# A change to a kernel

A Trainium2 kernel in raw Bass. Each change is traced through the code before it is run; then its result is given, and at the end why.

## The inputs

From the reference program:

~~~python
D_MODEL = 1024
BATCH = 1
SEQ = 512
DEPTH = 2
N_MIXERS = 2
N_CONV_LAYERS = (DEPTH + N_MIXERS - 1) // N_MIXERS
N_ATTN_LAYERS = DEPTH // N_MIXERS
NORM_EPS = 1e-6
CONV_WIDTH = 3
HEAD_DIM = 64
HEADS_PER_GROUP = D_MODEL // HEAD_DIM
DILATED_GROUPS = ((128, 1), (512, 4), (2048, 16))
N_ATTN_GROUPS = len(DILATED_GROUPS)
QKV_WIDTH = N_ATTN_GROUPS * 3 * HEADS_PER_GROUP * HEAD_DIM
ROPE_THETA = 10000.0
N_EXPERT_GROUPS = 4
EXPERTS_PER_GROUP = 4
N_EXPERTS = N_EXPERT_GROUPS * EXPERTS_PER_GROUP
FINE_TOP_K = 2
EXPERT_FF = D_MODEL // 2
kernel_name = "hybrid_shortconv_dilated_attn_hmoe"
_drawn_inputs = setup_inputs
def setup_inputs(seed: int = 0) -> dict:
    key = jax.random.key(seed)
    ks = jax.random.split(key, 20)
    f32 = jnp.float32
    nrm = lambda k, shape, s: jax.random.normal(k, shape, f32) * s
    d_s = D_MODEL ** -0.5
    return {
        "x": nrm(ks[0], (BATCH, SEQ, D_MODEL), 1.0),
        "positions": jnp.broadcast_to(jnp.arange(SEQ, dtype=jnp.int32), (BATCH, SEQ)),
        "norm_mix": 1.0 + nrm(ks[1], (DEPTH, D_MODEL), 0.05),
        "norm_ffn": 1.0 + nrm(ks[2], (DEPTH, D_MODEL), 0.05),
        "norm_final": 1.0 + nrm(ks[3], (D_MODEL,), 0.05),
        "conv_w_in": nrm(ks[4], (N_CONV_LAYERS, D_MODEL, 3 * D_MODEL), d_s),
        "conv_w": nrm(ks[5], (N_CONV_LAYERS, CONV_WIDTH, D_MODEL), CONV_WIDTH ** -0.5),
        "conv_w_out": nrm(ks[6], (N_CONV_LAYERS, D_MODEL, D_MODEL), d_s),
        "attn_w_qkv": nrm(ks[7], (N_ATTN_LAYERS, D_MODEL, QKV_WIDTH), d_s),
        "attn_w_o": nrm(ks[8], (N_ATTN_LAYERS, D_MODEL, D_MODEL), d_s),
        "w_coarse": nrm(ks[9], (DEPTH, D_MODEL, N_EXPERT_GROUPS), d_s),
        "b_coarse": nrm(ks[10], (DEPTH, N_EXPERT_GROUPS), 0.01),
        "w_fine": nrm(ks[11], (DEPTH, N_EXPERT_GROUPS, D_MODEL, EXPERTS_PER_GROUP), d_s),
        "b_fine": nrm(ks[12], (DEPTH, N_EXPERT_GROUPS, EXPERTS_PER_GROUP), 0.01),
        "w_gate": nrm(ks[13], (DEPTH, N_EXPERTS, D_MODEL, EXPERT_FF), d_s),
        "w_up": nrm(ks[14], (DEPTH, N_EXPERTS, D_MODEL, EXPERT_FF), d_s),
        "w_down": nrm(ks[15], (DEPTH, N_EXPERTS, EXPERT_FF, D_MODEL), EXPERT_FF ** -0.5),
    }
def setup_inputs(seed=0):
    import zlib
    import numpy as np
    out = dict(_drawn_inputs(seed))
    spreads = {}
    factors = {'b_coarse': 6.709, 'b_fine': 3.953}
    for name, (base, spread) in spreads.items():
        noise = np.random.default_rng([zlib.crc32(name.encode()), seed]).standard_normal(out[name].shape)
        drawn = base * np.exp(spread * noise) if base else spread * noise
        out[name] = __import__('jax').numpy.asarray(drawn.astype(out[name].dtype))
    for name, factor in factors.items():
        out[name] = (out[name] * factor).astype(out[name].dtype)
    return out
~~~

## The kernel

This version passes the check below. Parts that the changes do not touch are left out, as marked.

~~~python
from contextlib import ExitStack
import numpy as np
import concourse.bass as bass
from concourse import mybir
ALU = mybir.AluOpType
ACT = mybir.ActivationFunctionType
AX = mybir.AxisListType
F = mybir.dt.float32
FR = mybir.dt.float32r
BF = mybir.dt.bfloat16
I32 = mybir.dt.int32
P = 128
D = 1024
S = 512
NT = S // P
KD = D // P
FF = 512
KF = FF // P
NG, NPG = 4, 4
NE = NG * NPG
HD = 64
NATT = 3
KB = 1024
EPS = 1e-6
NEG = -1e30
CAND = NE * NT
MAX_ITEMS = NE + 2 * S // P
MIN_ITEMS = NE
ITEM_COLS = 32
KEYS = S + 2 * P
# ... lines 31 to 35 left out
def build(nc, x, positions, norm_mix, norm_ffn, norm_final, conv_w_in, conv_w, conv_w_out, attn_w_qkv,
# ... lines 37 to 52 left out
    with ExitStack() as ctx:
        base = -(-nc.sbuf_base // 64) * 64
        def at(name, shape, dt, off):
            return nc.alloc_sbuf_tensor_at(name, shape, dt, offset=base + int(off))
        A, B = 0, 16 * KB
        C = B + 32 * KB
        DR = C + 32 * KB
        E = DR + 24 * KB
        FG = E + int(72.25 * KB)
# ... lines 62 to 65 left out
        xT_hi_all = at("xT_hi_all", [P, KD, S], FR, B)
        xT_lo_all = at("xT_lo_all", [P, KD, S], FR, B + 16 * KB)
# ... lines 68 to 85 left out
        hn = [at(f"hn{i}", [P, D], F, FG + 4 * KB * i) for i in range(2)]
        gain = at("gain", [P, D], F, FG + 8 * KB)
# ... lines 88 to 97 left out
        def temp(name, shape, dt=F):
            n = 4 * int(np.prod(shape[1:]))
            t = at(name, shape, dt, rt_off[0])
            rt_off[0] += -(-n // 32) * 32
            assert rt_off[0] <= E + int(56.25 * KB)
            return t
        g_off = [G]
        def keep(name, shape, dt=F):
            n = (2 if dt == BF else 4) * int(np.prod(shape[1:]))
            t = at(name, shape, dt, g_off[0])
# ... lines 108 to 125 stand in the diff
        rstd = keep("rstd", [P, NT])
        neghalf = keep("neghalf", [P, 1])
# ... lines 128 to 130 left out
        gates = keep("gates", [P, 2, NT])
# ... lines 132 to 134 left out
        dest_col = keep("dest_col", [P, 1], I32)
        items = keep("items", [1, ITEM_COLS + 2], I32)
# ... lines 137 to 143 stand in the diff
        def start_temp(name, shape, dt=F):
            t = at(name, shape, dt, s_off[0])
            s_off[0] += -(-4 * int(np.prod(shape[1:])) // 32) * 32
            return t
# ... lines 148 to 155 left out
        row_i = start_temp("row_i", [P, 1], I32)
        row_m = start_temp("row_m", [P, 1], I32)
# ... lines 158 to 190 stand in the diff
        ps = ctx.enter_context(nc.psum_tensor("ps", [P, 8, 512], F))
        def sem(name):
            return ctx.enter_context(nc.semaphore(name))
        gain_in = sem("gain_in")
        x_in = [sem(f"x_in{r}") for r in range(NT)]
        sp_passed, pool_passed, dve_passed = sem("sp_passed"), sem("pool_passed"), sem("dve_passed")
        pos_in, conv_in = sem("pos_in"), sem("conv_in")
        router_in = sem("router_in")
# ... lines 199 to 204 left out
        ssq_ready, rstd_ready, hn_ready, h_ready = sem("ssq_ready"), sem("rstd_ready"), sem("hn_ready"), sem("h_ready")
        x_turned, x_hi, x_lo = sem("x_turned"), sem("x_hi"), sem("x_lo")
# ... lines 207 to 211 left out
        hn_stored = [sem(f"hn_stored{i}") for i in range(2)]
        out_stored = [sem(f"out_stored{i}") for i in range(2)]
        rope_in, rope_added, qk_turned, qkT_ready, v_ready = (
            sem("rope_in"), sem("rope_added"), sem("qk_turned"), sem("qkT_ready"), sem("v_ready"))
        pads_cleared = sem("pads_cleared")
        q_padded, inverted, scaled = sem("q_padded"), sem("inverted"), sem("scaled")
        scored, masked, expd, p_turned, pt_a, pt_b, pv_done, o_stored = (
# ... lines 219 to 224 stand in the diff
            sem("pos_done"), sem("onehots"), sem("list_step"), sem("valid_ready"),
            sem("rank_done"), sem("item_oh_ready"), sem("items_done"))
        routed = sem("routed")
        M = []
        for l in range(2):
            M.append({k: sem(f"m{l}_{k}") for k in (
# ... lines 231 to 255 left out
        def _(sp):
# ... lines 257 to 276 left out
            def later_weights(l):
                with sp.Fori(0, NE - 2) as i:
                    gate_up(l, i + 1, 4, i)
# ... lines 280 to 286 stand in the diff
                    down(l, expert(i), 8, i)
                down(l, expert(later), 4, later)
            def y_back(l):
                later = later_items(sp)
                sp.wait_ge(M[l]["ystored"], later * 16 + 16)
                sp.sem_inc(sp_passed, 1)
# ... lines 293 to 296 left out
            def qkv_unit(j, rev, chunk):
                col = (chunk % NATT) * (3 * D) + (chunk // NATT) * 512 + (j % 6 // 2) * D
                dense(U_QKV + j, rev, w_qkv_v[:, 4 * (j % 2):4 * (j % 2) + 4, bass.ds(col, 512)])
# ... lines 300 to 309 stand in the diff
            for r in range(NT):
                sp.dma_start(h[:, r, :], x_v[:, r, :]).then_inc(x_in[r], 16)
                if r == 0:
# ... lines 313 to 323 stand in the diff
                dense(U_OUT + j, 0, w_out_v[:, 4 * (j % 2):4 * (j % 2) + 4, 512 * (j // 2):512 * (j // 2) + 512])
            def store_rows(first):
                for r in range(NT):
                    sp.wait_ge(hn_ready, first + r + 1)
                    sp.dma_start(hn_dram[r * P:(r + 1) * P, :], hn[r % 2][:, :]).then_inc(hn_stored[r % 2], 16)
            sp.wait_ge(mix_lo, 8)
# ... lines 330 to 364 left out
        def _(pool):
            steps = [0]
            def after(ins):
                steps[0] += 1
                ins.then_inc(pool_step, 1)
                pool.wait_ge(pool_step, steps[0])
            def rstd_tile(first, r):
                pool.wait_ge(ssq_ready, first + r + 1)
                after(pool.tensor_scalar(msq[:, r:r + 1], ssq[:, r:r + 1], 1.0 / D, EPS, ALU.mult, ALU.add))
                pool.tensor_tensor(rstd[:, r:r + 1], msq[:, r:r + 1], neghalf[:, :], ALU.pow).then_inc(rstd_ready, 1)
            def rstd_tiles(first):
                for r in range(NT):
                    rstd_tile(first, r)
# ... lines 378 to 394 stand in the diff
            pool.iota(dest_id[:, :, :], pattern=[[S, 2], [P, NT]], base=-2 * S, channel_multiplier=1, allow_small_or_imprecise_dtypes=True)
            pool.iota(cand_c[:, :], pattern=[[0, 1]], base=0, channel_multiplier=1, allow_small_or_imprecise_dtypes=True)
            pool.iota(row_i[:, :], pattern=[[0, 1]], base=0, channel_multiplier=1)
            pool.iota(dil0[:, :, :], pattern=[[0, 32], [1, 4]], base=0, channel_multiplier=0,
                      allow_small_or_imprecise_dtypes=True).then_inc(consts_ready, 1)
            rstd_tiles(0)
            after(pool.memset(mask[:, :, :], 0.0))
            for r in range(NT):
# ... lines 403 to 405 left out
                after(pool.affine_select(out=win, in_=win, compare_op=ALU.is_ge, fill=NEG, base=P - r,
                                         pattern=[[1, NT], [4, P]], channel_multiplier=-4))
                last = pool.affine_select(out=mask[:, r, S:S + P], in_=mask[:, r, S:S + P], compare_op=ALU.is_ge,
                                          fill=NEG, base=0, pattern=[[-1, P]], channel_multiplier=1)
            pool.wait_ge(rows_ready, 1)
            for r in range(NT):
                last = pool.affine_select(out=mask[:, r, S + P:KEYS], in_=dil[:, :, :].rearrange("p b q -> p (b q)"),
                                          compare_op=ALU.is_ge, fill=NEG, base=0, pattern=[[-1, P]],
                                          channel_multiplier=1)
# ... lines 415 to 421 stand in the diff
                for stored in hn_stored:
# ... lines 423 to 456 left out
            def rope_sum(g4):
                for r in range(NT):
                    pool.wait_ge(rope_in, g4 + r + 1)
# ... lines 460 to 466 stand in the diff
                with pool.Fori(0, NATT) as g:
# ... lines 468 to 471 left out
                pool.wait_ge(qkT_ready, s * 24 + 24 + 4)
# ... lines 473 to 479 stand in the diff
        def _(act):
            def hi(uc, rev=0):
                act.wait_ge(raw_in[uc % RAW], rev * 32 + (uc // RAW + 1) * 16)
                act.wait_ge(unit_done, rev * 6 + uc + 1)
                act.activation(W_hi[uc % SPLIT][:, :, :], raw[uc % RAW][:, :, :], ACT.Copy).then_inc(split_hi, 1)
            def square(r, first, ready, count):
                act.wait_ge(ready, count)
                if first + r:
                    act.wait_ge(ssq_ready, first + r)
                act.activation(square_out[:, :], h[:, r, :], ACT.Square,
                               accum_out=ssq[:, r:r + 1]).then_inc(ssq_ready, 1)
            def turn_hi(stage, r):
                act.wait_ge(x_turned, 4 * min(stage, 3) + r + 1)
                act.activation(xT_hi_all[:, :, r * P:(r + 1) * P],
                               ps[:, 2 * r:2 * r + 2, :].rearrange("p a (k n) -> p (a k) n", n=P), ACT.Copy
                               ).then_inc(x_hi, 1)
            def squares_and_turn(stage, first, ready):
                for r in range(NT):
                    if r == NT - 1:
                        turn_hi(stage, 0)
                    square(r, first, *ready(r))
                for r in range(1, NT):
# ... lines 502 to 507 stand in the diff
                act.wait_ge(s["done"], rev * 6 + c + 1)
                act.activation(MW_hi[c % MSPLIT][:, :, :], m_raw[c % MRAW][:, :, :], ACT.Copy).then_inc(s["hi"], 1)
# ... lines 510 to 569 left out
            with act.Fori(0, 2) as c:
                for q in range(3):
                    hi(2 * q + 2, c)
                    for b in range(4):
                        if q == 0:
                            wait_in_block(act, c, 0, b)
                            act.activation(c_gate[:, b, :], ps[:, b, :], ACT.Copy).then_inc(c_ready, 1)
                        if q == 2:
                            act.wait_ge(gated, c * 4 + b + 1 + 4)
                            act.activation(mixT_hi[:, bass.ds(c * 4 + b, 1), :].rearrange("p a n -> p (a n)"),
                                           conv_o[:, b, :], ACT.Copy).then_inc(mix_hi, 1)
# ... lines 581 to 587 stand in the diff
            hi(U_QKV + 1)
            squares_and_turn(2, 8, lambda r: (h_ready, 4 + r + 1))
            def softmax_exp(w, s32):
                act.wait_ge(masked, s32 + w + 1 + 2)
                act.activation(prob[w % 2][:, :], prob[w % 2][:, :], ACT.Exp, bias=neg_max[:, w:w + 1],
                               scale=-1.0, accum_out=denom[:, w:w + 1]).then_inc(expd, 1)
# ... lines 594 to 636 left out
            for j in range(4):
                act.activation(xT_hi_all[:, 2 * j:2 * j + 2, :].rearrange("p a n -> p (a n)"), out_blocks(j), ACT.Copy
# ... lines 639 to 645 stand in the diff
                square(r, 16, h_ready, 12 + r + 1)
        @block.vector
        def _(dve):
            steps = [0]
            def after(ins):
                steps[0] += 1
                ins.then_inc(dve_step, 1)
                dve.wait_ge(dve_step, steps[0])
# ... lines 654 to 686 left out
            def turn_lo(stage, r):
                dve.wait_ge(x_hi, 4 * stage + r + 1)
                sl = slice(r * P, (r + 1) * P)
                dve.tensor_tensor(xT_lo_all[:, :, sl],
                                  ps[:, 2 * r:2 * r + 2, :].rearrange("p a (k n) -> p (a k) n", n=P),
                                  xT_hi_all[:, :, sl].bitcast(F), ALU.subtract).then_inc(x_lo, 1)
            def norm_and_turn(k, first, stage, made):
                for r in range(made, NT):
                    norm_row(k, first, r)
                    if r == NT - 1 and stage == 0:
                        lo(0)
                    if r >= 1:
# ... lines 699 to 799 stand in the diff
                dve.tensor_tensor(MW_lo[c % MSPLIT][:, :, :], m_raw[c % MRAW][:, :, :],
                                  MW_hi[c % MSPLIT][:, :, :].bitcast(F), ALU.subtract).then_inc(s["lo"], 1)
# ... lines 802 to 885 left out
            after(dve.tensor_scalar(row_m[:, :], row_i[:, :], 3, None, ALU.bitwise_and))
# ... lines 887 to 900 stand in the diff
                def link(ins, k):
                    ins.then_inc(dve_step, 1)
                    dve.wait_ge(dve_step, c * (4 * conv_chain) + (base_step + k + 1))
                for q in range(3):
# ... lines 905 to 929 left out
                    if q == 2:
                        for b in range(4):
# ... lines 932 to 934 left out
                            dve.tensor_tensor(dst, conv_o[:, b, :], src, ALU.subtract).then_inc(mix_lo, 1)
                    lo(2 * q + 3, c)
# ... lines 937 to 948 stand in the diff
            combine(0, 2, 8)
            router_split(1)
# ... lines 951 to 997 left out
            for j in range(4):
                dve.wait_ge(x_hi, 12 + j + 1)
                dve.tensor_tensor(xT_lo_all[:, 2 * j:2 * j + 2, :].rearrange("p a n -> p (a n)"), out_blocks(j),
                                  xT_hi_all[:, 2 * j:2 * j + 2, :].rearrange("p a n -> p (a n)").bitcast(F),
                                  ALU.subtract).then_inc(x_lo, 1)
            lo(54)
# ... lines 1004 to 1014 stand in the diff
        def _(pe):
            def turn_rows(first):
                for r in range(NT):
                    pe.wait_ge(hn_ready, first + r + 1)
                    for k in range(KD):
                        rows = hn[r % 2][:, k * P:(k + 1) * P]
                        ins = pe.transpose(ps[:, 2 * r + k // 4, (k % 4) * P:(k % 4 + 1) * P], rows, ident[:, :])
                    ins.then_inc(x_turned, 1)
            def project(u0, xh, xl, split, halves):
                for c in range(2):
                    for kh in range(2):
# ... lines 1026 to 1029 left out
                        for r in range(NT):
# ... lines 1031 to 1033 left out
                                              W_lo[u % 2][:, k, :], kh == 0 and k == 0, kh == 1 and k == 3)
                            if kh == 1 and r < NT - 1:
# ... lines 1036 to 1076 stand in the diff
                xl = xT_lo_all[:, 0:2, :].rearrange("p a (k n) -> p (a k) n", n=P)
                ah, al = (t[:, 2, :].rearrange("p (k n) -> p k n", n=P) for t in (xT_hi_all, xT_lo_all))
# ... lines 1079 to 1142 left out
            with pe.Fori(0, 2) as c:
                for q in range(3):
                    for kh in range(2):
                        uc = 2 * q + kh
                        pe.wait_ge(split_lo, c * 6 + RAW + uc + 1)
                        for b in range(4):
# ... lines 1149 to 1154 left out
                                              kh == 0 and k == 0, kh == 1 and k == 3)
                            if kh == 1 and b < 3:
# ... lines 1157 to 1163 stand in the diff
            pe.sem_inc(v_ready, 4)
            pe.sem_inc(rope_added, 2)
# ... lines 1166 to 1172 left out
            with pe.Fori(0, 2) as s:
# ... lines 1174 to 1231 left out
                for w in range(32):
# ... lines 1233 to 1239 left out
                    for n in range(6):
                        ins = pe.transpose(ps[:, 4 + n // 4, (n % 4) * P:(n % 4 + 1) * P],
                                           prob[w % 2][:, n * P:(n + 1) * P], ident[:, :])
# ... lines 1243 to 1249 stand in the diff
        "attn_w_o", "w_coarse", "b_coarse", "w_fine", "b_fine", "w_gate", "w_up", "w_down"]
def kernel(**inputs):
# ... lines 1252 to 1263 left out
~~~

## The check

Each version is built for the chip and then run in the instruction-level simulator with its race detector on. The run must end, and the outputs must be finite and agree with the reference within bounds. A version can fail by a data race, a semaphore race, a deadlock, NaN or inf, wrong values, a read of memory that it has not written, or a refusal by the build. The simulator fills memory that was never written with NaN and refuses most reads of bytes that still belong to an earlier tile.

## Change 1, to the kernel above

~~~diff
--- before.py
+++ after.py
@@ -108,18 +108,23 @@
             g_off[0] += -(-n // 32) * 32
             return t
         ident = keep("ident", [P, P])
-        below = keep("below", [P, P])
-        ones = keep("ones", [P, P])
+        ones_r = keep("ones_r", [P, P], FR)
+        ones = ones_r[:, :].bitcast(F)
         iota_f = keep("iota_f", [P, P])
         mask = keep("mask", [P, NT, KEYS], BF)
         cos_t = keep("cos_t", [P, NT, HD])
         sin_t = keep("sin_t", [P, NT, HD])
-        conv_rows = keep("conv_rows", [24, P])
         conv_c = keep("conv_c", [P, 24])
         wc_raw = keep("wc_raw", [P, KD, NG])
         wf_raw = keep("wf_raw", [P, NG, KD, NPG])
         wr2 = keep("wr2", [P, KD, 40], FR)
         wr = keep("wr", [P, KD, 20])
+        gain_p = keep("gain_p", [P, KD])
+        fold = keep("fold", [40, 20])
+        below_r = keep("below_r", [P, P], FR)
+        tie = keep("tie", [P, 16])
+        cand_at = keep("cand_at", [P, CAND])
+        earlier = keep("earlier", [CAND, CAND])
         bias_r = keep("bias_r", [P, 20])
         ssq = keep("ssq", [P, NT])
         msq = keep("msq", [P, NT])
@@ -137,7 +142,6 @@
         dest_id = keep("dest_id", [P, 2, NT])
         cand_j = keep("cand_j", [P, 1])
         cand_c = keep("cand_c", [P, 1])
-        rank4 = keep("rank4", [P, 4])
         exp512 = keep("exp512", [P, NE])
         assert base + g_off[0] <= nc.sbuf_usable_end, (base + g_off[0], nc.sbuf_usable_end)
         s_off = [E + int(56.25 * KB)]
@@ -158,33 +162,31 @@
         row_mf = start_temp("row_mf", [P, 1])
         dil = start_temp("dil", [P, 32, 4])
         dil0 = start_temp("dil0", [P, 32, 4])
-        lgT = at("lgT", [40, S], F, FG + 12 * KB)
+        below = start_temp("below", [P, P])
+        conv_rows = start_temp("conv_rows", [24, P])
+        cand_key = start_temp("cand_key", [P, CAND])
+        own_key = start_temp("own_key", [P, 1])
+        lgT = at("lgT", [40, S], F, E + int(48.25 * KB))
         lg = temp("lg", [P, NT, 20])
-        m1 = temp("m1", [P, NT])
-        m2 = temp("m2", [P, NT])
+        beats = at("beats", [P, NT * 5, 4, 4], F, FG + 8 * KB)
+        place = temp("place", [P, NT, 5, 4])
+        best = temp("best", [P, NT, 5])
         t4 = temp("t4", [P, NT, NG])
         oh_g = temp("oh_g", [P, NT, NG])
-        t16 = temp("t16", [P, NT, NG, NPG])
-        fsel = temp("fsel", [P, NT, NPG])
-        o1 = temp("o1", [P, NT, NPG])
-        o2 = temp("o2", [P, NT, NPG])
-        e1 = temp("e1", [P, NT, NG, NPG])
-        e2 = temp("e2", [P, NT, NG, NPG])
-        used = temp("used", [P, NT, NE])
+        e12 = temp("e12", [P, 2, NT, NE])
+        apart = temp("apart", [P, NT, NE])
+        used = temp("used", [P, NT, NE], FR)
+        slot_base = temp("slot_base", [P, NT, NE])
         row_count = temp("row_count", [P, NE])
-        row_counts = temp("row_counts", [P, NT, NE])
+        row_counts = temp("row_counts", [P, NE, NT], FR)
         ptop = temp("ptop", [P, NT])
         ex = temp("ex", [P, NT])
         rs = temp("rs", [P, NT])
-        slot_f = temp("slot_f", [P, 2, NT])
         slot_i = temp("slot_i", [P, 2, NT], I32)
         lane_i = temp("lane_i", [P, 2, NT], I32)
-        blk_i = temp("blk_i", [P, 2, NT], I32)
-        exp_i = temp("exp_i", [P, 2, NT], I32)
-        lane_f = temp("lane_f", [P, 2, NT])
         cand_f = temp("cand_f", [P, 2, NT])
-        lane_oh = [at(f"lane_oh{i}", [P, P], FR, FG + 14 * KB + 512 * i) for i in range(2)]
-        blk_oh = [temp(f"blk_oh{i}", [P, CAND], FR) for i in range(2)]
+        lane_oh = at("lane_oh", [P, 2, NT, P], FR, B + 28 * KB)
+        blk_oh = at("blk_oh", [P, 2, NT, CAND], FR, B + 26 * KB)
         valid = temp("valid", [P, 1])
         item_oh = temp("item_oh", [CAND, ITEM_COLS + 1])
         item_v = temp("item_v", [CAND, 1])
@@ -219,6 +221,7 @@
             sem("scored"), sem("masked"), sem("expd"), sem("p_turned"), sem("pt_a"), sem("pt_b"),
             sem("pv_done"), sem("o_stored"))
         logits_copied, logits_turned = sem("logits_copied"), sem("logits_turned")
+        row_scaled = sem("row_scaled")
         wr_ready, logits_done, ex_in, ex_out, used_ready = (
             sem("wr_ready"), sem("logits_done"), sem("ex_in"), sem("ex_out"), sem("used_ready"))
         pos_done, onehots, list_step, valid_ready, rank_done, item_oh_ready, items_done = (
@@ -280,7 +283,7 @@
                     down(l, i, 8, i)
                 sp.wait_ge(routed, 2 * l + 2)
                 def expert(i):
-                    return sp.value_load(items[0:1, bass.ds(i, 1)], min_val=0, max_val=CAND - 1) % NE
+                    return sp.value_load(items[0:1, bass.ds(i, 1)], min_val=0, max_val=CAND - 1) // NPG
                 later = later_items(sp)
                 with sp.Fori(NE - 2, later) as i:
                     gate_up(l, expert(i + 1), 4, i)
@@ -300,10 +303,12 @@
             def norm_gain(k):
                 sp.dma_start(gain[:, :], gains[k].to_broadcast([P, D])).then_inc(gain_in, 16)
             def router_weights(l):
-                sp.dma_start(wc_raw[:, :, :], w_coarse[l].rearrange("(p k) g -> p k g", k=KD)).then_inc(router_in, 16)
+                sp.dma_start(wc_raw[:, :, :], w_coarse[l].rearrange("(k p) g -> p k g", p=P)).then_inc(router_in, 16)
                 for g in range(NG):
-                    sp.dma_start(wf_raw[:, g, :, :], w_fine[l, g].rearrange("(p k) e -> p k e", k=KD)
+                    sp.dma_start(wf_raw[:, g, :, :], w_fine[l, g].rearrange("(k p) e -> p k e", p=P)
                                  ).then_inc(router_in, 16)
+                sp.dma_start(gain_p[:, :], norm_ffn[l].rearrange("(k p) -> p k", p=P),
+                             allow_slow_non_contiguous=True).then_inc(router_in, 16)
                 sp.dma_start(bias_r[:, 0:NG], b_coarse[l:l + 1, :].to_broadcast([P, NG])).then_inc(router_in, 16)
                 sp.dma_start(bias_r[:, NG:NG + NE], b_fine[l].rearrange("(o g) e -> o (g e)", o=1)
                              .to_broadcast([P, NE])).then_inc(router_in, 16)
@@ -313,11 +318,11 @@
                     norm_gain(0)
             sp.dma_start(pos_i[:, :], pos_v).then_inc(pos_in, 16)
             sp.dma_start(conv_rows[:, :], conv_w.rearrange("l t (j p) -> (l t j) p", p=P)).then_inc(conv_in, 16)
-            router_weights(0)
             with sp.Fori(0, 2) as c:
                 for q, col in enumerate((D, 2 * D, 0)):
                     for kh in range(2):
                         dense(2 * q + kh, c, w_in_v[:, 4 * kh:4 * kh + 4, bass.ds(c * 512 + col, 512)])
+            router_weights(0)
             sp.wait_ge(hn_ready, 4)
             norm_gain(1)
             for j in range(4):
@@ -378,17 +383,28 @@
             after(pool.memset(ident[:, :], 0.0))
             after(pool.affine_select(out=ident[:, :], in_=ident[:, :], compare_op=ALU.not_equal, fill=1.0, base=0,
                                      pattern=[[-1, P]], channel_multiplier=1))
-            pool.memset(ones[:, :], 1.0)
+            after(pool.memset(ones[:, :], 1.0))
+            pool.tensor_copy(ones_r[:, :], ones[:, :])
             after(pool.memset(neghalf[:, :], -0.5))
             after(pool.affine_select(out=below[:, :], in_=ones[:, :], compare_op=ALU.is_gt, fill=0.0, base=0,
                                      pattern=[[1, P]], channel_multiplier=-1))
+            after(pool.tensor_copy(below_r[:, :], below[:, :]))
             inv = (np.float32(ROPE_THETA) ** (-np.arange(0, HD, 2, dtype=np.float32) / np.float32(HD))).astype(np.float32)
             for j in range(32):
                 last = pool.memset(inv_f[:, j:j + 1], float(inv[j]))
             last.then_inc(consts_ready, 1)
             pool.memset(u_pad[:, :, :, 0:1], 0.0)
-            for j in range(4):
-                pool.memset(rank4[:, j:j + 1], float(4 - j))
+            after(pool.memset(tie[:, :], 1.1754944e-38))
+            for j in range(1, 4):
+                pool.memset(tie[:, 4 * j:5 * j], 0.0)
+            after(pool.memset(fold[:, :], 0.0))
+            for j in range(2):
+                after(pool.affine_select(out=fold[:, :], in_=fold[:, :], compare_op=ALU.not_equal, fill=1.0,
+                                         base=-20 * j, pattern=[[-1, 20]], channel_multiplier=1))
+            pool.iota(cand_at[:, :], pattern=[[P, CAND]], base=0, channel_multiplier=0,
+                      allow_small_or_imprecise_dtypes=True)
+            pool.iota(cand_key[:, :], pattern=[[1, NE], [NE, NT]], base=0, channel_multiplier=0,
+                      allow_small_or_imprecise_dtypes=True)
             for e in range(NE):
                 pool.memset(exp512[:, e:e + 1], float(S * e))
             pool.iota(iota_f[:, :], pattern=[[1, P]], base=0, channel_multiplier=0, allow_small_or_imprecise_dtypes=True)
@@ -415,7 +431,7 @@
             last.then_inc(consts_ready, 1)
             def moe_rows(l):
                 s = M[l]
-                pool.wait_ge(x_lo, (8, 20)[l])
+                pool.wait_ge(logits_turned, 4 * l + 4)
                 pool.memset(x_rows[:, :], 0.0).then_inc(s["cleared"], 1)
                 pool.wait_ge(s["cleared"], 1)
                 pool.wait_ge(routed, 2 * l + 2)
@@ -460,7 +476,22 @@
                     pool.wait_ge(qk_turned, g4 + r + 1)
                     pool.tensor_tensor(qk_rot[:, r, :], rope_a[r % 2][:, :], rope_b[r % 2][:, :], ALU.add
                                        ).then_inc(rope_added, 1)
-            rstd_tiles(4)
+            def gain_row(first, r):
+                pool.wait_ge(row_scaled, first // 2 + r - 1)
+                row = hn[r % 2][:, :].rearrange("p (k q) -> p k q", k=KD)
+                pool.tensor_tensor(row, row, gain[:, :].rearrange("p (q k) -> p k q", k=KD), ALU.mult
+                                   ).then_inc(hn_ready, 1)
+            def router_rows(k, first):
+                pool.wait_ge(gain_in, 16 * (k + 1))
+                rstd_tile(first, 0)
+                rstd_tile(first, 1)
+                gain_row(first, 0)
+                rstd_tile(first, 2)
+                gain_row(first, 1)
+                rstd_tile(first, 3)
+                gain_row(first, 2)
+                gain_row(first, 3)
+            router_rows(1, 4)
             moe_rows(0)
             rstd_tiles(8)
             with pool.Fori(0, 2) as s:
@@ -473,7 +504,7 @@
                 pool.sem_inc(pool_passed, 1)
                 pool.memset(q_pad[0][HD:P, :, :], 0.0)
                 pool.memset(q_pad[1][0:HD, :, :], 0.0).then_inc(pads_cleared, 1)
-            rstd_tiles(12)
+            router_rows(3, 12)
             moe_rows(1)
             rstd_tiles(16)
         @block.scalar
@@ -502,6 +533,25 @@
                     if stage == 0 and r == 2:
                         hi(0)
                     turn_hi(stage, r)
+            def scale_row(l, r):
+                act.wait_ge(rstd_ready, 8 * l + 4 + r + 1)
+                if r >= 2:
+                    act.wait_ge(hn_stored[r % 2], 32 * l + 16)
+                act.activation(hn[r % 2][:, :].rearrange("p (k q) -> p k q", k=KD),
+                               h[:, r, :].rearrange("p (q k) -> p k q", k=KD), ACT.Copy, scale=rstd[:, r:r + 1]
+                               ).then_inc(row_scaled, 1)
+            def router_rows(l, stage):
+                first = 8 * l + 4
+                square(0, first, h_ready, 8 * l + 1)
+                square(1, first, h_ready, 8 * l + 2)
+                scale_row(l, 0)
+                square(2, first, h_ready, 8 * l + 3)
+                scale_row(l, 1)
+                for r in range(NT):
+                    turn_hi(stage, r)
+                square(3, first, h_ready, 8 * l + 4)
+                scale_row(l, 2)
+                scale_row(l, 3)
             def m_hi(l, c, rev):
                 s = M[l]
                 act.wait_ge(s["raw_in"][c % MRAW], rev * 16 + (c // MRAW + 1) * 16)
@@ -581,7 +631,7 @@
                     hi(2 * q + 3, c)
             hi(14)
             hi(15)
-            squares_and_turn(1, 4, lambda r: (h_ready, r + 1))
+            router_rows(0, 1)
             experts_begin(0)
             experts(0)
             hi(U_QKV)
@@ -639,7 +689,7 @@
                                ).then_inc(x_hi, 1)
             hi(54)
             hi(55)
-            squares_and_turn(4, 12, lambda r: (h_ready, 8 + r + 1))
+            router_rows(1, 4)
             experts_begin(1)
             experts(1)
             for r in range(NT):
@@ -699,101 +749,107 @@
                         turn_lo(stage, r - 1)
                 turn_lo(stage, NT - 1)
             def router_split(l):
-                dve.wait_ge(router_in, 16 * 7 * (l + 1))
-                dve.tensor_copy(wr[:, :, 0:NG], wc_raw[:, :, :])
-                after(dve.tensor_copy(wr[:, :, NG:20].rearrange("p k (g e) -> p k g e", g=NG),
-                                      wf_raw[:, :, :, :].rearrange("p g k e -> p k g e")))
+                dve.wait_ge(router_in, 16 * 8 * (l + 1))
+                dve.tensor_tensor(wr[:, :, 0:NG], wc_raw[:, :, :], gain_p[:, :].unsqueeze(2).to_broadcast([P, KD, NG]),
+                                  ALU.mult)
+                for g in range(NG):
+                    last = dve.tensor_tensor(wr[:, :, NG + NPG * g:NG + NPG * (g + 1)], wf_raw[:, g, :, :],
+                                             gain_p[:, :].unsqueeze(2).to_broadcast([P, KD, NPG]), ALU.mult)
+                after(last)
                 after(dve.tensor_copy(wr2[:, :, 0:20], wr[:, :, :]))
                 dve.tensor_tensor(wr2[:, :, 20:40], wr[:, :, :], wr2[:, :, 0:20].bitcast(F), ALU.subtract
                                   ).then_inc(wr_ready, 1)
             def bc(ap, n):
                 return ap.unsqueeze(len(ap.shape)).to_broadcast(list(ap.shape) + [n])
-            def first_max(o, vals, mx):
-                after(dve.tensor_reduce(mx[:, :], vals, AX.X, ALU.max))
-                after(dve.tensor_tensor(o, vals, bc(mx[:, :], 4), ALU.is_equal))
-                after(dve.tensor_tensor(o, o, rank4[:, :].unsqueeze(1).to_broadcast([P, NT, 4]), ALU.mult))
-                after(dve.tensor_reduce(rs[:, :], o, AX.X, ALU.max))
-                after(dve.tensor_tensor(o, o, bc(rs[:, :], 4), ALU.is_equal))
-            def route(l):
-                dve.wait_ge(logits_done, l + 1)
-                dve.tensor_copy(lgT[:, :], ps[0:40, 6, :]).then_inc(logits_copied, 1)
-                dve.wait_ge(logits_turned, l + 1)
-                parts = ps[:, 4, 0:40 * NT].rearrange("p (r n) -> p r n", r=NT)
-                after(dve.tensor_tensor(lg[:, :, :], parts[:, :, 20:40],
-                                        bias_r[:, :].unsqueeze(1).to_broadcast([P, NT, 20]), ALU.add))
-                after(dve.tensor_tensor(lg[:, :, :], parts[:, :, 0:20], lg[:, :, :], ALU.add))
-                coarse = lg[:, :, 0:NG]
-                first_max(oh_g[:, :, :], coarse, m1)
-                dve.tensor_tensor(t4[:, :, :], coarse, bc(m1[:, :], 4), ALU.subtract).then_inc(ex_in, 1)
-                after(dve.tensor_tensor(t16[:, :, :, :], lg[:, :, NG:20].rearrange("p r (g e) -> p r g e", g=NG),
-                                        bc(oh_g[:, :, :], NPG), ALU.mult))
-                after(dve.tensor_reduce(fsel[:, :, :], t16[:, :, :, :].rearrange("p r g e -> p r e g"), AX.X, ALU.add))
-                first_max(o1[:, :, :], fsel[:, :, :], m1)
-                after(dve.scalar_tensor_tensor(out=fsel[:, :, :], in0=o1[:, :, :], scalar=NEG, in1=fsel[:, :, :],
-                                               op0=ALU.mult, op1=ALU.add))
-                first_max(o2[:, :, :], fsel[:, :, :], m2)
-                dve.wait_ge(ex_out, 2 * l + 1)
-                dve.tensor_tensor(ex[:, :], m2[:, :], m1[:, :], ALU.subtract).then_inc(ex_in, 1)
-                after(dve.tensor_reduce(rs[:, :], t4[:, :, :], AX.X, ALU.add))
-                after(dve.reciprocal(ptop[:, :], rs[:, :]))
-                for o, ee in ((o1, e1), (o2, e2)):
-                    last = dve.tensor_tensor(ee[:, :, :, :], bc(oh_g[:, :, :], NPG),
-                                             o[:, :, :].unsqueeze(2).to_broadcast([P, NT, NG, NPG]), ALU.mult)
-                after(last)
-                dve.tensor_tensor(used[:, :, :], e1[:, :, :, :].rearrange("p r g e -> p r (g e)"),
-                                  e2[:, :, :, :].rearrange("p r g e -> p r (g e)"), ALU.add).then_inc(used_ready, 1)
+            def logits_copy(l, r):
+                dve.wait_ge(logits_done, 4 * l + r + 1)
+                dve.tensor_copy(lgT[:, r * P:(r + 1) * P], ps[0:40, 2 * r, 0:P]).then_inc(logits_copied, 1)
+            def logits_scale(l, r):
+                dve.wait_ge(rstd_ready, 8 * l + 4 + r + 1)
+                dve.wait_ge(logits_turned, 4 * l + r + 1)
+                return dve.scalar_tensor_tensor(out=lg[:, r, :], in0=ps[:, 2 * r + 1, 0:20],
+                                                scalar=rstd[:, r:r + 1], in1=bias_r[:, :], op0=ALU.mult, op1=ALU.add)
+            def route(l, stage):
+                for r in range(NT):
+                    turn_lo(stage, r)
+                for r in range(3):
+                    logits_copy(l, r)
+                logits_scale(l, 0)
+                logits_scale(l, 1)
+                logits_copy(l, 3)
+                logits_scale(l, 2)
+                after(logits_scale(l, 3))
+                fours = lg[:, :, :].rearrange("p r (g e) -> p (r g) e", e=4)
+                fine = lg[:, :, NG:20].rearrange("p r (g e) -> p r g e", g=NG)
+                places = place[:, :, :, :].rearrange("p r g e -> p (r g) e")
+                after(dve.tensor_tensor(beats[:, :, :, :], fours.unsqueeze(2).to_broadcast([P, NT * 5, 4, 4]),
+                                        bc(fours, 4), ALU.subtract))
+                after(dve.tensor_tensor(beats[:, :, :, :].rearrange("p n i j -> p n (i j)"),
+                                        beats[:, :, :, :].rearrange("p n i j -> p n (i j)"),
+                                        tie[:, :].unsqueeze(1).to_broadcast([P, NT * 5, 16]), ALU.is_ge))
+                after(dve.tensor_reduce(places, beats[:, :, :, :], AX.X, ALU.add))
+                after(dve.tensor_scalar(oh_g[:, :, :], place[:, :, 0, :], 0.0, None, ALU.is_equal))
+                def pick(o, level, op):
+                    return dve.scalar_tensor_tensor(out=o.rearrange("p r (g e) -> p r g e", g=NG), in0=place[:, :, 1:5, :],
+                                                    scalar=level, in1=bc(oh_g[:, :, :], NPG), op0=op, op1=ALU.mult)
+                pick(used[:, :, :], 2.0, ALU.is_lt).then_inc(used_ready, 1)
                 dve.wait_ge(used_ready, 2 * l + 1)
-                after(dve.tensor_reduce(row_count[:, :], used[:, :, :].rearrange("p r e -> p e r"), AX.X, ALU.add))
-                dve.tensor_copy(row_counts[:, :, :], row_count[:, :].unsqueeze(1).to_broadcast([P, NT, NE])
-                                ).then_inc(used_ready, 1)
-                dve.wait_ge(ex_out, 2 * l + 2)
-                after(dve.tensor_scalar(rs[:, :], ex[:, :], 1.0, None, ALU.add))
-                after(dve.reciprocal(rs[:, :], rs[:, :]))
-                after(dve.tensor_tensor(gates[:, 0, :], ptop[:, :], rs[:, :], ALU.mult))
-                after(dve.tensor_tensor(gates[:, 1, :], gates[:, 0, :], ex[:, :], ALU.mult))
+                after(dve.tensor_reduce(row_count[:, :], used[:, :, :].bitcast(F).rearrange("p r e -> p e r"), AX.X,
+                                        ALU.add))
+                dve.tensor_copy(row_counts[:, :, :], bc(row_count[:, :], NT)).then_inc(used_ready, 1)
+                pick(e12[:, 0], 0.0, ALU.is_equal)
+                after(pick(e12[:, 1], 1.0, ALU.is_equal))
+                after(dve.tensor_tensor(apart[:, :, :], e12[:, 1], e12[:, 0], ALU.subtract))
                 dve.wait_ge(pos_done, l + 1)
-                after(dve.tensor_tensor(used[:, :, :], ps[:, 5, 0:64].rearrange("p (r e) -> p r e", r=NT),
+                after(dve.tensor_tensor(slot_base[:, :, :], ps[:, 5, 0:64].rearrange("p (r e) -> p r e", r=NT),
                                         exp512[:, :].unsqueeze(1).to_broadcast([P, NT, NE]), ALU.add))
-                for c, ee in enumerate((e1, e2)):
-                    ev = ee[:, :, :, :].rearrange("p r g e -> p r (g e)")
-                    after(dve.tensor_tensor(ev, ev, used[:, :, :], ALU.mult))
-                    last = dve.tensor_reduce(slot_f[:, c, :], ev, AX.X, ALU.add)
-                after(last)
-                after(dve.tensor_copy(slot_i[:, :, :], slot_f[:, :, :]))
-                dve.tensor_scalar(lane_i[:, :, :], slot_i[:, :, :], P - 1, None, ALU.bitwise_and)
-                dve.tensor_scalar(exp_i[:, :, :], slot_i[:, :, :], 9, None, ALU.arith_shift_right)
-                after(dve.tensor_scalar(blk_i[:, :, :], slot_i[:, :, :], 7, NT - 1, ALU.arith_shift_right,
-                                        ALU.bitwise_and))
-                dve.tensor_copy(lane_f[:, :, :], lane_i[:, :, :])
-                dve.tensor_copy(slot_f[:, :, :], exp_i[:, :, :])
-                after(dve.tensor_copy(cand_f[:, :, :], blk_i[:, :, :]))
-                after(dve.scalar_tensor_tensor(out=cand_f[:, :, :], in0=cand_f[:, :, :], scalar=float(NE),
-                                               in1=slot_f[:, :, :], op0=ALU.mult, op1=ALU.add))
+                after(dve.tensor_tensor(e12[:, :, :, :], e12[:, :, :, :],
+                                        slot_base[:, :, :].unsqueeze(1).to_broadcast([P, 2, NT, NE]), ALU.mult))
+                after(dve.tensor_reduce(cand_f[:, :, :], e12[:, :, :, :], AX.X, ALU.add))
+                after(dve.tensor_copy(slot_i[:, :, :], cand_f[:, :, :]))
+                after(dve.tensor_scalar(lane_i[:, :, :], slot_i[:, :, :], P - 1, None, ALU.bitwise_and))
                 dve.tensor_scalar(valid[0:CAND, :], ps[0:CAND, 6, 0:1], cand_j[0:CAND, :], None, ALU.is_gt
                                   ).then_inc(valid_ready, 1)
-                for n in range(8):
-                    r, c = n // 2, n % 2
-                    if n == 4:
+                after(dve.tensor_tensor(cand_f[:, :, :], cand_f[:, :, :], lane_i[:, :, :], ALU.subtract))
+                for c in range(2):
+                    dve.tensor_tensor(lane_oh[:, c], iota_f[:, :].unsqueeze(1).to_broadcast([P, NT, P]),
+                                      bc(lane_i[:, c], P), ALU.is_equal)
+                    after(dve.tensor_tensor(blk_oh[:, c], cand_at[:, :].unsqueeze(1).to_broadcast([P, NT, CAND]),
+                                            bc(cand_f[:, c], CAND), ALU.is_equal))
+                    dve.tensor_tensor(blk_oh[:, c], blk_oh[:, c].bitcast(F), bc(dest_id[:, c], CAND), ALU.mult
+                                      ).then_inc(onehots, 1)
+                    if c == 0:
                         dve.wait_ge(rank_done, l + 1)
                         dve.wait_ge(valid_ready, l + 1)
                         after(dve.tensor_copy(item_v[:, :], ps[0:CAND, 7, 0:1]))
                         dve.tensor_scalar(item_oh[:, 0:ITEM_COLS], iota_f[0:CAND, 0:ITEM_COLS], item_v[:, :],
                                           valid[0:CAND, :], ALU.is_equal, ALU.mult).then_inc(item_oh_ready, 1)
-                    if n >= 2:
-                        dve.wait_ge(list_step, 8 * l + n - 1)
-                    dve.tensor_scalar(lane_oh[n % 2][:, :], iota_f[:, :], lane_f[:, c, r:r + 1], None, ALU.is_equal)
-                    dve.tensor_scalar(blk_oh[n % 2][:, :], iota_f[:, 0:CAND], cand_f[:, c, r:r + 1],
-                                      dest_id[:, c, r:r + 1], ALU.is_equal, ALU.mult).then_inc(onehots, 1)
                 dve.wait_ge(items_done, l + 1)
                 dve.tensor_scalar(items[:, ITEM_COLS:ITEM_COLS + 1], ps[0:1, 6, 64 + ITEM_COLS:65 + ITEM_COLS],
                                   -1.0, None, ALU.add)
                 dve.tensor_scalar(items[:, ITEM_COLS + 1:], ps[0:1, 6, 64 + ITEM_COLS:65 + ITEM_COLS],
                                   -2.0, None, ALU.add)
                 dve.tensor_copy(items[:, 0:ITEM_COLS], ps[0:1, 6, 64:64 + ITEM_COLS]).then_inc(routed, 1)
-                dve.wait_ge(list_step, 8 * l + 8)
+                dve.wait_ge(list_step, l + 1)
                 after(dve.tensor_scalar(dest_list[:, :], ps[:, 5, 128:128 + CAND], float(2 * S), None, ALU.add))
                 dve.tensor_scalar(tok_list[:, :], dest_list[:, :], 2 * S + S - 1, None, ALU.bitwise_and
                                   ).then_inc(routed, 1)
+                after(dve.tensor_reduce(best[:, :, :].rearrange("p r g -> p (r g)"), fours, AX.X, ALU.max))
+                dve.tensor_tensor(t4[:, :, :], lg[:, :, 0:NG], bc(best[:, :, 0], 4), ALU.subtract).then_inc(ex_in, 1)
+                after(dve.tensor_tensor(apart[:, :, :].rearrange("p r (g e) -> p r g e", g=NG),
+                                        apart[:, :, :].rearrange("p r (g e) -> p r g e", g=NG), fine, ALU.mult))
+                dve.tensor_reduce(ex[:, :], apart[:, :, :], AX.X, ALU.add).then_inc(ex_in, 1)
+                m_lo(l, 0, 0)
+                m_lo(l, 1, 0)
+                m_lo(l, 2, 0)
+                dve.wait_ge(ex_out, 2 * l + 1)
+                after(dve.tensor_reduce(rs[:, :], t4[:, :, :], AX.X, ALU.add))
+                after(dve.reciprocal(ptop[:, :], rs[:, :]))
+                dve.wait_ge(ex_out, 2 * l + 2)
+                after(dve.tensor_scalar(rs[:, :], ex[:, :], 1.0, None, ALU.add))
+                after(dve.reciprocal(rs[:, :], rs[:, :]))
+                after(dve.tensor_tensor(gates[:, 0, :], ptop[:, :], rs[:, :], ALU.mult))
+                after(dve.tensor_tensor(gates[:, 1, :], gates[:, 0, :], ex[:, :], ALU.mult))
             def m_lo(l, c, rev):
                 s = M[l]
                 dve.wait_ge(s["hi"], rev * 6 + c + 1)
@@ -887,14 +943,16 @@
             after(dve.tensor_copy(row_mf[:, :], row_m[:, :]))
             after(dve.tensor_scalar(dil0[:, :, :], dil0[:, :, :], row_mf[:, :], None, ALU.is_equal))
             dve.tensor_scalar(dil[:, :, :], dil0[:, :, :], -NEG, NEG, ALU.mult, ALU.add).then_inc(rows_ready, 1)
-            after(dve.tensor_scalar(row_m[:, :], row_i[:, :], 4, None, ALU.arith_shift_right))
+            dve.tensor_scalar(cand_j[:, :], row_mf[:, :], float(P), -0.5, ALU.mult, ALU.add)
+            after(dve.tensor_scalar(row_m[:, :], row_i[:, :], 2, None, ALU.arith_shift_right))
+            after(dve.tensor_scalar(own_key[:, :], row_mf[:, :], float(NE), None, ALU.mult))
             after(dve.tensor_copy(row_mf[:, :], row_m[:, :]))
-            dve.tensor_scalar(cand_j[:, :], row_mf[:, :], float(P), -0.5, ALU.mult, ALU.add)
+            after(dve.tensor_tensor(own_key[:, :], own_key[:, :], row_mf[:, :], ALU.add))
+            after(dve.tensor_scalar(earlier[:, :], cand_key[0:CAND, :], own_key[0:CAND, :], None, ALU.is_gt))
             dve.wait_ge(trig_done, 1)
             for half, sign in ((0, -1.0), (32, 1.0)):
                 dve.tensor_copy(cos_t[:, :, half:half + 32], trig[:, 1])
                 after(dve.tensor_scalar(sin_t[:, :, half:half + 32], trig[:, 0], sign, None, ALU.mult))
-            router_split(0)
             base_step = steps[0]
             conv_chain = 5
             with dve.Fori(0, 2) as c:
@@ -937,12 +995,9 @@
             steps[0] = base_step + 2 * 4 * conv_chain
             lo(14)
             lo(15)
+            router_split(0)
             residual_add(0, U_OUT)
-            norm_and_turn(1, 4, 1, 0)
-            for c in range(2):
-                m_lo(0, c, 0)
-            route(0)
-            m_lo(0, 2, 0)
+            route(0, 1)
             experts(0)
             lo(U_QKV)
             lo(U_QKV + 1)
@@ -1004,11 +1059,7 @@
             lo(55)
             dve.wait_ge(h_back, 16)
             residual_add(1, U_O)
-            norm_and_turn(3, 12, 4, 0)
-            for c in range(2):
-                m_lo(1, c, 0)
-            route(1)
-            m_lo(1, 2, 0)
+            route(1, 4)
             experts(1)
             combine(1, 4, 16)
         @block.tensor
@@ -1036,41 +1087,57 @@
                                 ins.then_inc(proj_done, 1)
                         ins.then_inc(unit_done, 1)
             def router(l):
+                for r in range(NT):
+                    pe.wait_ge(h_ready, 8 * l + r + 1)
+                    for k in range(KD):
+                        ins = pe.transpose(ps[:, 2 * r + k // 4, (k % 4) * P:(k % 4 + 1) * P],
+                                           h[:, r, k * P:(k + 1) * P], ident[:, :])
+                    ins.then_inc(x_turned, 1)
                 pe.wait_ge(wr_ready, l + 1)
-                pe.wait_ge(x_lo, (4 if l == 0 else 16) + 4)
-                for k in range(KD):
-                    for n, xt in enumerate((xT_hi_all, xT_lo_all)):
-                        ins = pe.matmul(ps[0:40, 6, :], wr2[:, k, :], xt[:, k, :], start=(k == 0 and n == 0),
-                                        stop=(k == KD - 1 and n == 1))
-                ins.then_inc(logits_done, 1)
-                pe.wait_ge(logits_copied, l + 1)
-                for r in range(NT):
-                    ins = pe.transpose(ps[:, 4, 40 * r:40 * r + 40], lgT[:, r * P:(r + 1) * P], ident[0:40, 0:40])
-                ins.then_inc(logits_turned, 1)
+                def logits(r):
+                    pe.wait_ge(x_lo, (4 if l == 0 else 16) + r + 1)
+                    for k in range(KD):
+                        for n, xt in enumerate((xT_hi_all, xT_lo_all)):
+                            ins = pe.matmul(ps[0:40, 2 * r, 0:P], wr2[:, k, :], xt[:, k, r * P:(r + 1) * P],
+                                            start=(k == 0 and n == 0), stop=(k == KD - 1 and n == 1))
+                    ins.then_inc(logits_done, 1)
+                def turn_logits(r):
+                    pe.wait_ge(logits_copied, 4 * l + r + 1)
+                    pe.matmul(ps[:, 2 * r + 1, 0:20], lgT[:, r * P:(r + 1) * P], fold[:, :], start=True, stop=True
+                              ).then_inc(logits_turned, 1)
+                logits(0)
+                logits(1)
+                logits(2)
+                turn_logits(0)
+                turn_logits(1)
+                logits(3)
+                turn_logits(2)
+                turn_logits(3)
                 pe.wait_ge(used_ready, 2 * l + 1)
-                pe.matmul(ps[:, 5, 0:NT * NE], below[:, :], used[:, :, :].rearrange("p r e -> p (r e)"), start=True,
+                pe.matmul(ps[:, 5, 0:NT * NE], below_r[:, :], used[:, :, :].rearrange("p r e -> p (r e)"), start=True,
                           stop=False)
                 for q in range(NT - 1):
-                    pe.matmul(ps[:, 5, NE * (q + 1):NT * NE], ones[:, :],
+                    pe.matmul(ps[:, 5, NE * (q + 1):NT * NE], ones_r[:, :],
                               used[:, q, :].unsqueeze(1).to_broadcast([P, NT - 1 - q, NE]), start=False,
                               stop=(q == NT - 2))
                 pe.wait_ge(used_ready, 2 * l + 2)
-                pe.matmul(ps[0:CAND, 6, 0:1], row_counts[:, :, :].rearrange("p j e -> p (j e)"), ones[:, 0:1],
+                pe.matmul(ps[0:CAND, 6, 0:2], row_counts[:, :, :].rearrange("p e j -> p (e j)"), ones_r[:, 0:2],
                           start=True, stop=True).then_inc(pos_done, 1)
                 pe.wait_ge(valid_ready, l + 1)
-                pe.matmul(ps[0:CAND, 7, 0:1], below[0:CAND, 0:CAND], valid[0:CAND, :], start=True, stop=True
+                pe.matmul(ps[0:CAND, 7, 0:1], earlier[:, :], valid[0:CAND, :], start=True, stop=True
                           ).then_inc(rank_done, 1)
-                for n in range(8):
-                    if n == 4:
+                for c in range(2):
+                    pe.wait_ge(onehots, 2 * l + c + 1)
+                    for r in range(NT):
+                        ins = pe.matmul(ps[:, 5, 128:128 + CAND], lane_oh[:, c, r, :], blk_oh[:, c, r, :],
+                                        start=(c + r == 0), stop=(c == 1 and r == NT - 1))
+                    if c == 0:
                         pe.wait_ge(item_oh_ready, l + 1)
                         pe.matmul(ps[0:1, 6, 64:64 + ITEM_COLS], cand_c[0:CAND, :], item_oh[:, 0:ITEM_COLS],
                                   start=True, stop=True)
                         pe.matmul(ps[0:1, 6, 64 + ITEM_COLS:65 + ITEM_COLS], valid[0:CAND, :], ones[0:CAND, 0:1],
                                   start=True, stop=True).then_inc(items_done, 1)
-                    pe.wait_ge(onehots, 8 * l + n + 1)
-                    ins = pe.matmul(ps[:, 5, 128:128 + CAND], lane_oh[n % 2][:, :], blk_oh[n % 2][:, :],
-                                    start=(n == 0), stop=(n == 7))
-                    ins.then_inc(list_step, 1)
+                ins.then_inc(list_step, 1)
             def experts(l):
                 s = M[l]
                 xh = xT_hi_all[:, 0:2, :].rearrange("p a (k n) -> p (a k) n", n=P)
@@ -1157,7 +1224,6 @@
                                 ins.then_inc(block_done, 1)
                         ins.then_inc(unit_done, 1)
             project(U_OUT, mixT_hi, mixT_lo, mix_lo, (5, 8))
-            turn_rows(4)
             router(0)
             experts(0)
             turn_rows(8)
@@ -1243,7 +1309,6 @@
                     ins.then_inc(p_turned, 1)
                 weighted(31)
             project(U_O, xT_hi_all, xT_lo_all, x_lo, (14, 16))
-            turn_rows(12)
             router(1)
             experts(1)
 _INS = ["x", "positions", "norm_mix", "norm_ffn", "norm_final", "conv_w_in", "conv_w", "conv_w_out", "attn_w_qkv",
~~~

### Trace

1. Hunks in order.
- Keeps: `ones_r` FR with `ones` as its bitcast; `gain_p`, `fold`, `below_r`, `tie`, `cand_at`, `earlier` new; `rank4` gone; `below` and `conv_rows` become start temps, with `cand_key`, `own_key`.
- Temps: `lgT` moves to E+48.25 KB; `beats` placed at FG+8 KB; `lane_oh` at B+28 KB, `blk_oh` at B+26 KB; `row_counts` becomes [P, NE, NT].
- Semaphore `row_scaled` new. SP: expert is `// NPG`; router weights use `(k p)` and also load `gain_p`; their call moves later.
- Pool: constants; `moe_rows` waits on `logits_turned`; `gain_row` and `router_rows` replace `rstd_tiles(4)` and `rstd_tiles(12)`.
- ACT: `scale_row`, `router_rows`.
- DVE: `router_split` folds the gain; `route` is rewritten; `norm_and_turn` for stages 1 and 4 is gone; `earlier` is built.
- PE: the router transposes `h` itself, one logit group per row; `turn_rows(4)` and `turn_rows(12)` are gone.

2. Candidate numbering. `row_counts` puts candidate 4e+j at column 4e+j. `cand_key` is e+16j. For row p, `own_key` is 16(p&3)+(p>>2), the same key. `earlier[p,c]` is 1 where key(c) > key(p), so the matmul counts valid candidates with smaller keys. With `cand_j` = 128(p&3)−0.5, every j=0 candidate is valid, because its count exceeds −0.5. Items 0..15 are therefore experts 0..15, which agrees with SP loading expert i directly. Candidate 63 gives 63 // 4 = 15. The slot is 512e+pos; minus its lane it is 128(4e+blk), which `cand_at` = 128c matches. The numbering is consistent.

3. Is `row_mf` rewritten too early? `cand_j` and `own_key` read it before `after(dve.tensor_copy(row_mf...))`. The `own_key` multiply is waited through `after`, and `cand_j` was issued before it on a FIFO engine. No trouble there.

4. Top two. `beats` holds l_j − l_i, compared with `tie`. The tie values are the smallest normal for j ≥ i and 0 for j < i: the memsets clear [4:5], [8:10], [12:15], disjoint slices after a waited memset. On the diagonal 0 ≥ 1.17e-38 is false. `place` is a rank 0..3; `is_lt 2.0` selects two, and ranks 0 and 1 give `e12`. Each place is unique barring subnormal differences.

5. Router PSUM. Row r is transposed into banks 2r and 2r+1 after `h_ready` 8l+r+1. `logits(r)` writes bank 2r only after `x_lo` r+1, when both the ACT read and the DVE read of those banks are over. `turn_logits(r)` writes bank 2r+1 after `logits_copied`. Bank 5 is rewritten by the position matmul after `used_ready`, which follows `logits_scale(l, 2)` and its readers. Bank 6 is written after the row 3 copy; the item matmuls in bank 6 follow `item_oh_ready`, which follows the `valid` read. The bank order holds as far as it is printed; the left-out `residual_add` decides when the project banks are free.

6. `blk_oh` occupies B+26..28 KB and `lane_oh` B+28..32 KB, inside `xT_lo_all` (B+16..32 KB). The last readers of that tensor here are the `logits(3)` matmuls. DVE has passed `logits_turned` 4l+4 before the one-hots, and PE's matmuls complete in program order, so those reads have ended. The same argument covers Pool's new wait for `x_rows`.

7. Operands. `logits_scale` has one PSUM tensor, one SBUF tensor and an SBUF pointer scalar, within the rule of one PSUM tensor input. The count matmul takes two columns of `ones_r`; only column 0 is read. `below_r` and `ones_r` are written by Pool `tensor_copy`, with exact values 0 and 1. `fold` is [40,20] with ones at p=n and p=n+20, which adds hi and lo.

8. Counts. `gain_row(first, r)` waits for `row_scaled` at first//2+r−1: for first=4, r=0..3 gives 1..4; for first=12 it gives 5..8. ACT increments four times per layer, so these match. `router_in` gets 8 DMAs per layer (1+4+1+2), and the wait is 16·8(l+1). `scale_row` for r=2 waits `hn_stored[0]` ≥ 32l+16, the store of row 0. ACT squares row 3 before `scale_row(l, 2)`, so Pool's `rstd_tile(first, 3)` does not depend on that store. No cycle appears.

9. `beats` against `gain`. `gain = at("gain", [P, D], F, FG + 8 * KB)` covers FG+8..12 KB. `beats = at("beats", [P, NT * 5, 4, 4], F, FG + 8 * KB)` covers 20·16·4 = 1280 bytes from the same start, so it lies on gain[0:320]. Who still reads `gain` when DVE first writes `beats`? The reader is now Pool: `pool.tensor_tensor(row, row, gain[:, :].rearrange(...), ALU.mult)`, whose pattern covers all 1024 columns.

10. Pool order for l=0: rstd 0, rstd 1, gain_row 0, rstd 2, gain_row 1, rstd 3, gain_row 2, gain_row 3. The `beats` write on DVE follows `after(logits_scale(l, 3))`. Its waits are `rstd_ready` ≥ 8 and `logits_turned` ≥ 4. The eighth `rstd_ready` comes from rstd 3, issued before gain_row 2 and gain_row 3. `logits_turned` comes from PE, which waits `h_ready`, `wr_ready`, `x_lo`, `logits_copied`. `x_lo` comes from DVE after `x_hi`, and ACT's `x_hi` comes before `scale_row(l, 2)`.

11. Could another edge order it? `hn_ready`, the completion of `gain_row`, is waited by the SP store, but DVE's `route` has no `hn_ready` or `hn_stored` wait. The removed `norm_and_turn(1, 4, 1, 0)` did the gain work on DVE itself, with `hn_ready` consumed by PE's `turn_rows(4)`; both are gone. `dve.wait_ge(used_ready, ...)` and `pos_done` come after the `beats` writes and carry no Pool work either. Nothing orders gain_row 2 and 3 with the two `beats` writes.

12. Timing for l=0. gain_row 2 also needs `row_scaled` 3, which waits for row 0's DMA store; gain_row 3 waits for row 1's. A DMA has about 2 µs of fixed cost, and a two-input Pool op costs about 2.6 cycles per element, roughly 2.2 µs for 1024. DVE needs only a [P,20] operation after rstd 3 if PE has kept up. The overwrite can land before or during the reads, which would also corrupt the normalised rows sent to the experts. With l=1 the pattern repeats.

13. Weighing. Numbering, counts, PSUM banks and the one-hot overlay hold on the printed lines. The unordered pair, Pool's read of `gain` in `gain_row` 2 and 3 against DVE's write of `beats` at the same FG+8 KB bytes, exists on every schedule, so the race detector should report it in layer 0 before output values are compared. Wrong values would be the consequence behind it. The forecast is a data race.

Verdict before the run: it fails with a data race (chance of passing: 6 in 100).

### Result

The version read memory that it had not written, or went out of bounds.

~~~text
RuntimeError: Attempt to read data for sbuf tensor gain_87 (id: 44) accessed memory that's potentially conflicting with
  - beats_155 (line 56, 
~~~

## Trying a fix

Steps 9 to 11 found this fault: the refused read of gain_87 fits Pool's gain_row, and beats_155 is the tile written across its first 1280 bytes. Separate bytes are needed; a DVE wait alone would leave later gain loads able to overwrite beats.

~~~diff
--- before.py
+++ after.py
@@ -169,5 +169,5 @@
         lgT = at("lgT", [40, S], F, E + int(48.25 * KB))
         lg = temp("lg", [P, NT, 20])
-        beats = at("beats", [P, NT * 5, 4, 4], F, FG + 8 * KB)
+        beats = at("beats", [P, NT * 5, 4, 4], F, FG + 12 * KB)
         place = temp("place", [P, NT, 5, 4])
         best = temp("best", [P, NT, 5])
~~~

At FG+12 KB, beats starts where gain ends and takes 1280 bytes of the 2 KB that lgT vacated. The main risk is a left-out tile there, likely square_out. All four squares precede rstd_ready 8l+8, which DVE awaits before beats, so that overlay would be ordered. No count changes. The first fault may still have hidden another, especially in the moved lgT or the rewritten layer 1 routing. Chance of passing: 74 in 100.

The patched version passed the check.

The run confirms that bytes apart from `gain` suffice. It was not run on a chip, and it does not show which tile, if any, shares `FG + 12 * KB`; "likely square_out" is a guess. So is "would leave later gain loads able to overwrite beats", since the `norm_gain` calls after `norm_gain(1)` are in left-out lines; for the same reason, "Separate bytes are needed" is not shown against a cure by waits. The patch cures the fault, adds no wait and gives up no part of the change.

## Why change 1 failed

The governing rule is the check's own text: most reads of bytes that still belong to an earlier tile are refused. It applies between two separately named tensors placed by hand over the same bytes, once a read of one follows a write of the other and the bytes read have not been written again under the first name.

Before the change, the printed placements kept these lines safe: the routing tile `lgT` began at `FG + 12 * KB`, where `gain` ends, and no printed routing tile lay on `gain`. Separate bytes needed no order between the gain multiply and the comparisons.

A chip could be harmed too: the failing version lets comparison results replace gain values, and the Trainium skill's page "Trainium Architecture — The Big Picture" calls unsynchronised access to the same memory a real hazard. The failing version was not run on a chip.

The trace in hindsight. Steps 9 to 12 reached the real cause, the shared bytes and the missing order. Step 13 went wrong in the kind of failure. It said "the race detector should report it in layer 0" and assumed, without checking, that an unordered pair is reported as a race first. The check's text also says that the simulator "refuses most reads of bytes that still belong to an earlier tile".

Step 12 already held the evidence that the write could come first: row 2 waits on `act.wait_ge(hn_stored[r % 2], 32 * l + 16)`, a DMA with about 2 µs of fixed cost, while DVE needs only a [P,20] operation after rstd 3 if PE has kept up. It left this at "can land before or during the reads" and did not carry it into the verdict. Weighing write-first against read-first there would have pointed to a refused read. Moving `beats` alone made the patched version pass, so no second fault stood behind this one in the check.

To carry over. When a tensor is newly placed by hand over another's bytes, or the last reader of such a tensor moves to another engine, check that the new owner's first write is ordered after that reader's completion, directly or through a chain of waits. If the new owner's write can come first, a refused read of the old name may be reported in place of a race.
